# A change to a kernel

A Trainium2 kernel in raw Bass. Each change is traced through the code before it is run; then its result is given, and at the end why.

## The inputs

From the reference program:

~~~python
D_MODEL = 1024
BATCH = 1
SEQ = 512
DEPTH = 2
CONV_WIDTH = 3
HEAD_DIM = 64
N_HEADS = D_MODEL // HEAD_DIM
N_KV_GROUPS = 4
HEADS_PER_GROUP = N_HEADS // N_KV_GROUPS
N_BRANCH = 3
N_KV_SLOTS = 2 * N_BRANCH
CMP_BLOCK = 32
CMP_STRIDE = 16
CMP_HIDDEN = 256
SLC_BLOCK = 64
N_SELECT = 16
WINDOW = 512
Q_BLOCK = 128
FORCE_BONUS = 1000.0
ROPE_THETA = 10000.0
N_GROUPS = 4
EXPERTS_PER_GROUP = 8
N_EXPERTS = N_GROUPS * EXPERTS_PER_GROUP
TOP_K_INNER = 2
D_EXPERT = D_MODEL // 2
DISPATCH_ROWS = 256
RMS_EPS = 1e-6
kernel_name = 'hybrid_shortconv_nsa_hmoe'
_drawn_inputs = setup_inputs
def setup_inputs(seed: int = 0) -> dict:
    key = jax.random.key(seed)
    ks = iter(jax.random.split(key, 32))
    f32 = jnp.float32
    def nrm(shape, scale):
        return jax.random.normal(next(ks), shape, f32) * scale
    d = D_MODEL
    n_a = DEPTH // 2
    n_b = DEPTH - n_a
    gd = N_KV_GROUPS * HEAD_DIM
    qd = N_HEADS * HEAD_DIM
    cin = CMP_BLOCK * HEAD_DIM
    return {
        'x': nrm((BATCH, SEQ, d), 1.0),
        'positions': jnp.tile(jnp.arange(SEQ, dtype=jnp.int32)[None, :], (BATCH, 1)),
        'norm_mix': 1.0 + nrm((DEPTH, d), 0.02),
        'norm_ffn': 1.0 + nrm((DEPTH, d), 0.02),
        'conv_w_in': nrm((n_a, d, 3 * d), d ** -0.5),
        'conv_w': nrm((n_a, CONV_WIDTH, d), CONV_WIDTH ** -0.5),
        'conv_w_out': nrm((n_a, d, d), d ** -0.5),
        'norm_kv': 1.0 + nrm((d,), 0.02),
        'w_kv': nrm((d, N_KV_SLOTS * gd), d ** -0.5),
        'cmp_pos_k': nrm((CMP_BLOCK, HEAD_DIM), 0.1),
        'cmp_w1_k': nrm((cin, CMP_HIDDEN), cin ** -0.5),
        'cmp_w2_k': nrm((CMP_HIDDEN, HEAD_DIM), CMP_HIDDEN ** -0.5),
        'cmp_pos_v': nrm((CMP_BLOCK, HEAD_DIM), 0.1),
        'cmp_w1_v': nrm((cin, CMP_HIDDEN), cin ** -0.5),
        'cmp_w2_v': nrm((CMP_HIDDEN, HEAD_DIM), CMP_HIDDEN ** -0.5),
        'attn_w_in': nrm((n_b, d, qd + N_BRANCH * N_HEADS), d ** -0.5),
        'attn_w_out': nrm((n_b, qd, d), qd ** -0.5),
        'router_group_w': nrm((DEPTH, d, N_GROUPS), d ** -0.5),
        'router_group_b': nrm((DEPTH, N_GROUPS), 0.01),
        'router_expert_w': nrm((DEPTH, d, N_EXPERTS), d ** -0.5),
        'router_expert_b': nrm((DEPTH, N_EXPERTS), 0.01),
        'expert_w_gate': nrm((DEPTH, N_EXPERTS, d, D_EXPERT), d ** -0.5),
        'expert_w_up': nrm((DEPTH, N_EXPERTS, d, D_EXPERT), d ** -0.5),
        'expert_w_down': nrm((DEPTH, N_EXPERTS, D_EXPERT, d), D_EXPERT ** -0.5),
        'norm_final': 1.0 + nrm((d,), 0.02),
    }
def setup_inputs(seed=0):
    import zlib
    import numpy as np
    out = dict(_drawn_inputs(seed))
    spreads = {}
    factors = {'norm_kv': 6.137,
     'cmp_pos_k': 6.974,
     'router_group_b': 24.514,
     'norm_final': 8.478,
     'cmp_pos_v': 6.065}
    for name, (base, spread) in spreads.items():
        noise = np.random.default_rng([zlib.crc32(name.encode()), seed]).standard_normal(out[name].shape)
        drawn = base * np.exp(spread * noise) if base else spread * noise
        out[name] = __import__('jax').numpy.asarray(drawn.astype(out[name].dtype))
    for name, factor in factors.items():
        out[name] = (out[name] * factor).astype(out[name].dtype)
    return out
~~~

## The kernel

This version passes the check below. Parts that the changes do not touch are left out, as marked.

~~~python
from contextlib import ExitStack
import concourse.bass as bass
from concourse import mybir
ALU = mybir.AluOpType
ACT = mybir.ActivationFunctionType
AX = mybir.AxisListType
F32 = mybir.dt.float32
F32R = mybir.dt.float32r
BF16 = mybir.dt.bfloat16
I32 = mybir.dt.int32
U32 = mybir.dt.uint32
P = 128
S = 512
D = 1024
NT = S // P
NK = D // P
EPS = 1e-6
NEG = -1e30
HD = 64
NH = 16
NG = 4
HPG = NH // NG
NBR = 3
CMP = 32
STRIDE = 16
NCMP = (S - CMP) // STRIDE + 1
NBLK = 32
HID = 256
NJ = CMP // 2
SCALE = HD ** -0.5
# ... lines 31 to 33 left out
TWO_PI = (6.28125, 0.0019354820251464844, -1.7484556025237907e-07)
G = 4
EPG = 8
E = G * EPG
F = D // 2
# ... lines 39 to 45 stand in the diff
    def __init__(self, eng, sem, base=0):
        self.eng, self.sem, self.n, self.base = eng, sem, 0, base
    def step(self, ins):
        self.n += 1
        ins.then_inc(self.sem, 1)
        self.eng.wait_ge(self.sem, self.base + self.n)
class Mem:
    pass
def program(nc, a, out):
    with ExitStack() as ctx:
        m = Mem()
        m.a, m.out = a, out
        def sb(name, shape, dt=F32):
            return ctx.enter_context(nc.sbuf_tensor(name, shape, dt))
        def sem(name):
            return ctx.enter_context(nc.semaphore(name))
# ... lines 62 to 64 left out
            return m.stage_sems[-1]
        m.sem = stage_sem
        m.x = sb("x_res", [P, NT, D])
        m.raw = sb("raw", [P, NPIECE, PIECE])
        m.ident = sb("ident", [P, P])
# ... lines 70 to 76 stand in the diff
        m.wts = sb("wts", [P, NT, 2])
# ... lines 78 to 84 stand in the diff
        setup(nc, m)
        conv_mixer(nc, m)
        moe(nc, m, 0)
        combine(nc, m, 0)
        recycle_semaphores(nc, m)
        with ExitStack() as kvctx:
            shared_kv(nc, m, kvctx)
            attention(nc, m)
        moe(nc, m, 1)
        combine(nc, m, 1)
        final_norm(nc, m)
# ... lines 96 to 101 stand in the diff
    nc.clear_and_free_semaphores(m.stage_sems)
    m.stage_sems = []
    nc.all_engine_barrier()
def setup(nc, m):
    filled = m.sem("const_filled")
    m.x_in = [m.sem(f"x_in{t}") for t in range(NT)]
    with nc.Block() as block:
        @block.sync
        def _(sp):
            for t in range(NT):
                sp.dma_start(m.x[:, t, :], m.a["x"][0, t * P:(t + 1) * P, :]).then_inc(m.x_in[t], 16)
        @block.gpsimd
# ... lines 114 to 120 stand in the diff
                               pattern=[[-1, P]], channel_multiplier=1).then_inc(filled, 1)
            pool.affine_select(out=m.before[:], in_=m.ones[:], compare_op=ALU.is_gt, fill=0.0, base=0,
                               pattern=[[1, P]], channel_multiplier=-1).then_inc(filled, 1)
            pool.wait_ge(filled, 5)
            pool.tensor_copy(m.identb[:], m.ident[:]).then_inc(m.ready, 1)
# ... lines 126 to 132 left out
class Norm:
    def __init__(self, m, name, n):
        self.m, self.n = m, n
        self.ms, self.rt = m.sem(name + "_mean"), m.sem(name + "_root")
        self.own, self.xn = m.sem(name + "_own"), m.sem(name + "_normed")
# ... lines 138 to 142 left out
    def vector_stats(self, dve, tmp):
        m, own = self.m, Chain(dve, self.own)
        dve.tensor_scalar(m.ss[:, 4:8], m.ss[:, 0:4], 1.0 / D, EPS, ALU.mult, ALU.add).then_inc(self.ms, 1)
# ... lines 146 to 152 left out
    def vector_normed(self, dve, xn):
        for t in range(NT):
            dve.tensor_scalar(xn[:, t, :], self.m.x[:, t, :], self.m.rstd[:, self.n, t:t + 1], None,
                              ALU.mult).then_inc(self.xn, 1)
    def tensor(self, pe, xn):
        for t in range(NT):
            pe.wait_ge(self.xn, t + 1)
# ... lines 160 to 177 left out
def conv_mixer(nc, m):
# ... lines 179 to 181 left out
    with ExitStack() as ctx:
        def sb(name, shape, dt=F32):
            return ctx.enter_context(nc.sbuf_tensor(name, shape, dt))
# ... lines 185 to 190 left out
        xn = gated.rearrange("p k s -> p (k s)").rearrange("p (t d) -> p t d", t=NT)
# ... lines 192 to 195 left out
        zero = sb("c_zero", [P, D])
        s_zero, s_blank = m.sem("c_zero_set"), m.sem("c_blank_rows")
        nrm = Norm(m, "c", 0)
# ... lines 199 to 203 left out
        block = ctx.enter_context(nc.Block())
        w_in = a["conv_w_in"][0].rearrange("(p k) (c n w) -> n c p k w", k=NK, c=3, w=CW)
        @block.sync
        def _(sp):
# ... lines 208 to 211 left out
                if n >= 2:
                    sp.wait_ge(s_proj, 6 * (n - 1))
                for c in range(3):
                    sp.dma_start(win[:, n % 2, :, c, :], w_in[n, c]).then_inc(s_win[n % 2], 16)
# ... lines 216 to 223 stand in the diff
        @block.scalar
        def _(act):
            junk = y[:].rearrange("p b s -> p (b s)")
            sum_squares(act, m, s_sq, junk, lambda t: act.wait_ge(m.x_in[t], 16))
            nrm.scalar_root(act)
            act.wait_ge(s_gain, 16)
            nrm.evacuate(act, 0, [(hT, gain)])
# ... lines 231 to 237 left out
        def _(dve):
# ... lines 239 to 243 left out
            nrm.vector_stats(dve, tmp[:])
            nrm.vector_normed(dve, xn)
            dve.wait_ge(s_gain, 16)
            nrm.evacuate(dve, 1, [(hT, gain)])
# ... lines 248 to 263 left out
        def _(pe):
            nrm.tensor(pe, xn)
            nrm.wait_hT(pe)
            for j in range(NK):
# ... lines 268 to 271 left out
                for i, c in enumerate((1, 2, 0)):
                    for k in range(NK):
                        mm = pe.matmul(m.ps[3 * (j % 2) + i][:],
                                       win[:, n % 2, k, c, (j % 2) * P:(j % 2 + 1) * P], hT[:, k, :],
                                       start=(k == 0), stop=(k == NK - 1))
                    mm.then_inc(s_proj, 1)
# ... lines 278 to 280 left out
def project_out(pe, m, feats, w, s_o):
    for t in range(NT):
        for h in range(2):
            for k in range(NK):
                mm = pe.matmul(m.ps[2 * t + h][:], feats[:, k, t * P:(t + 1) * P], w[:, k, h * 512:(h + 1) * 512],
                               start=(k == 0), stop=(k == NK - 1))
            mm.then_inc(s_o, 1)
def add_residual(dve, m, s_o, s_res):
    for i in range(2 * NT):
        dve.wait_ge(s_o, i + 1)
        x = m.x[:, i // 2, (i % 2) * 512:(i % 2 + 1) * 512]
        dve.tensor_tensor(x, x, m.ps[i][:], ALU.add).then_inc(s_res, 1)
def piece_src(m, L, q, e):
    name = ("expert_w_gate", "expert_w_up", "expert_w_down")[q // 2]
    w = m.a[name][L]
# ... lines 296 to 299 left out
    return w[e] if isinstance(e, int) else w[bass.ds(e, 1)].rearrange("e p n -> (e p) n")
def prefetch(sp, m, L, slots=(0, 1, 4, 5, 2, 3)):
    piece = {0: 0, 1: 1, 4: 2, 5: 3, 2: 4, 3: 5}
    for slot in slots:
        q = piece[slot]
        sp.dma_start(m.raw[:, slot, :], piece_src(m, L, q, 0)).then_inc(m.load[L][slot], 16)
def router(nc, m, L, w):
    a = m.a
    with ExitStack() as ctx:
        def sb(name, shape, dt=F32):
            return ctx.enter_context(nc.sbuf_tensor(f"r{L}_{name}", shape, dt))
# ... lines 311 to 317 stand in the diff
        bias = sb("bias", [P, NL])
        lg = sb("lg", [P, NT, NL])
        t4 = [sb(f"t4_{i}", [P, NT, G]) for i in range(3)]
        el = sb("el", [P, NT, E])
        t32 = sb("t32", [P, NT, E])
        oh = [sb(f"oh{i}", [P, NT, E]) for i in range(2)]
        both = sb("both", [P, NT, E], BF16)
        c1 = [sb(f"c1_{i}", [P, NT]) for i in range(6)]
        slot = sb("slot", [P, NT, E])
        late = sb("late", [P, NT, E])
        falling = sb("falling", [P, E])
        t28 = sb("t28", [P, E, 8])
        ovn = sb("ovn", [P, E])
# ... lines 331 to 337 stand in the diff
        nrm = Norm(m, f"r{L}", 1 + 2 * L)
# ... lines 339 to 345 stand in the diff
            sp.dma_start(gb[:], a["norm_ffn"][L:L + 1, :].broadcast_to([P, D])).then_inc(s_gb, 16)
            with nc.allow_non_contiguous_dma(reason="router weights are 1% of the bytes"):
                sp.dma_start(wr[:, :, 0:G], a["router_group_w"][L].rearrange("(p k) g -> p k g", k=NK)).then_inc(s_w, 16)
                sp.dma_start(wr[:, :, G:], a["router_expert_w"][L].rearrange("(p k) g -> p k g", k=NK)).then_inc(s_w, 16)
                sp.dma_start(bias[:, 0:G], a["router_group_b"][L:L + 1, :].broadcast_to([P, G])).then_inc(s_w, 16)
                sp.dma_start(bias[:, G:], a["router_expert_b"][L:L + 1, :].broadcast_to([P, E])).then_inc(s_w, 16)
            w.load_second(sp)
        @block.scalar
        def _(act):
            nrm.scalar_root(act)
            nrm.evacuate(act, 0, [(hT, None)])
# ... lines 357 to 362 left out
        def _(pe):
            nrm.tensor(pe, xn)
            nrm.wait_hT(pe)
            pe.wait_ge(s_w, 64)
            for t in range(NT):
                for k in range(NK):
                    mm = pe.matmul(m.ps[0][:, t * NL:(t + 1) * NL], hT[:, k, t * P:(t + 1) * P], wr[:, k, :],
                                   start=(k == 0), stop=(k == NK - 1))
            mm.then_inc(s_lg, 1)
            pe.wait_ge(s_one, 1)
            for t in range(NT):
                for t2 in range(t + 1):
                    mm = pe.matmul(m.ps[1][:, t * E:(t + 1) * E], (m.before if t2 == t else m.ones)[:],
                                   both[:, t2, :], start=(t2 == 0), stop=(t2 == t))
            for t in range(NT):
                mm = pe.matmul(m.ps[1][:, NT * E:(NT + 1) * E], m.ones[:], both[:, t, :],
                               start=(t == 0), stop=(t == NT - 1))
            mm.then_inc(s_rank, 1)
        @block.vector
        def _(dve):
# ... lines 383 to 385 left out
            for t in range(NT):
                dve.scalar_tensor_tensor(out=xn[:, t, :], in0=m.x[:, t, :], scalar=m.rstd[:, nrm.n, t:t + 1],
                                         in1=gb[:], op0=ALU.mult, op1=ALU.mult).then_inc(nrm.xn, 1)
# ... lines 389 to 411 left out
            dve.tensor_tensor(t4[0][:], gl, bc(c1[0][:], G), ALU.subtract).then_inc(s_ge, 1)
# ... lines 413 to 421 left out
            dve.tensor_tensor(both[:], oh[0][:], oh[1][:], ALU.add).then_inc(s_one, 1)
            dve.tensor_tensor(c1[2][:], c1[1][:], c1[0][:], ALU.subtract).then_inc(s_ge, 1)
# ... lines 424 to 430 left out
            own.step(dve.tensor_scalar(base[:, 1, :], base[:, 1, :], float(C), float(C * E - C), ALU.mult, ALU.add))
            own.step(dve.tensor_tensor(base[:, 1, :], base[:, 1, :], base[:, 0, :], ALU.subtract))
            own.step(dve.tensor_scalar(late[:], rank, float(C) - 0.5, None, ALU.is_gt))
            own.step(dve.tensor_tensor(late[:], late[:], base[:, 1, :].unsqueeze(1).broadcast_to([P, NT, E]), ALU.mult))
            own.step(dve.tensor_tensor(slot[:], rank, base[:, 0, :].unsqueeze(1).broadcast_to([P, NT, E]), ALU.add))
            own.step(dve.tensor_tensor(slot[:], slot[:], late[:], ALU.add))
            for k in range(2):
                own.step(dve.tensor_tensor(t32[:], slot[:], oh[k][:], ALU.mult))
                own.step(dve.tensor_reduce(slotf[:, :, k], t32[:], AX.X, ALU.add))
            dve.tensor_copy(m.idx[:], slotf[:]).then_inc(s_slots, 1)
            dve.wait_ge(s_e, 1)
            own.step(dve.tensor_reduce(c1[4][:], t4[1][:], AX.X, ALU.add))
            dve.wait_ge(s_e, 2)
            own.step(dve.tensor_scalar(c1[5][:], c1[3][:], 1.0, None, ALU.add))
# ... lines 445 to 447 left out
            own.step(dve.tensor_tensor(tab[:], inc[0:1, :].unsqueeze(1).broadcast_to([1, N_OVF, E]),
                                       m.iota[0:1, 0:N_OVF].unsqueeze(2).broadcast_to([1, N_OVF, E]), ALU.is_le))
            own.step(dve.memset(tabf[:, 0:1], float(E - 1)))
            own.step(dve.tensor_reduce(tabf[:, 1:], tab[:], AX.X, ALU.add))
            own.step(dve.tensor_scalar(tabf[:], tabf[:], float(E - 1), None, ALU.min))
            own.step(dve.tensor_copy(m.ovf_e[:], tabf[:]))
            own.step(dve.tensor_copy(m.novf[:], inc[0:1, E - 1:E]))
# ... lines 455 to 468 stand in the diff
GATE, DOWN, UP = (0, 1), (2, 3), (4, 5)
HI = ("act", "act", "dve", "act", "dve", "act")
LO = ("dve", "dve", "dve", "pool", "dve", "dve")
class Weights:
    def __init__(self, nc, m, L, ctx):
        self.m, self.L, self.parts = m, L, {}
        self.s_hi = {"act": m.sem(f"w{L}_hi_act"), "dve": m.sem(f"w{L}_hi_dve")}
        self.s_lo = {"dve": m.sem(f"w{L}_lo_dve"), "pool": m.sem(f"w{L}_lo_pool")}
        self.s_used = m.sem(f"w{L}_used")
        self.make_room(nc, ctx, "gate_up", GATE + UP)
    def make_room(self, nc, ctx, name, pieces):
        hi, lo = (ctx.enter_context(nc.sbuf_tensor(f"w{self.L}_{name}_{part}", [P, len(pieces), PIECE], F32R))
                  for part in ("hi", "lo"))
        for n, k in enumerate(pieces):
            self.parts[k] = (hi[:, n, :], lo[:, n, :])
    def made(self, eng, table, c, k, last=False):
        who, first_step = table[k], isinstance(c, int) and c == 0
        down = sum(table[q] == who for q in DOWN)
        before = [q for q in range(k) if not (last and q in GATE) and not (first_step and q in DOWN)]
# ... lines 488 to 490 left out
    def used(self, eng, c, k, last=False):
        if isinstance(c, int) and c < 0 or isinstance(c, int) and c == 0 and k in DOWN:
            return
        if isinstance(c, int) and c == 0:
            eng.wait_ge(self.s_used, {0: 1, 1: 2, 4: 3, 5: 4}[k])
        else:
            eng.wait_ge(self.s_used, c * NPIECE - 2 + k + 1 - (2 if last else 0))
    def split(self, eng, who, c, k, last=False):
        raw, (hi, lo) = self.m.raw[:, k, :], self.parts[k]
        if HI[k] == who:
            may_wait(eng, self.m.load[self.L][k], (c if k in DOWN else c + 1) * 16)
            self.used(eng, c - 1, k)
            h = eng.activation(hi, raw, ACT.Copy) if who == "act" else eng.tensor_copy(hi, raw)
            h.then_inc(self.s_hi[who], 1)
        if LO[k] == who:
            self.made(eng, HI, c, k, last)
            self.used(eng, c - 1, k)
            eng.tensor_tensor(lo, raw, hi.bitcast(F32), ALU.subtract).then_inc(self.s_lo[who], 1)
    def load(self, sp, c, k, q, e):
        self.made(sp, LO, c - 1, k)
        sp.dma_start(self.m.raw[:, k, :], piece_src(self.m, self.L, q, e)).then_inc(self.m.load[self.L][k], 16)
    def split_first(self, eng, who):
        for k in GATE + UP:
            self.split(eng, who, 0, k)
    def load_second(self, sp):
        for k, q in zip(GATE + UP, range(4)):
            self.load(sp, 1, k, q, 1)
def experts(nc, m, L, w):
    with ExitStack() as ctx:
        def sb(name, shape, dt=F32):
            return ctx.enter_context(nc.sbuf_tensor(f"e{L}_{name}", shape, dt))
        def sem(name):
# ... lines 523 to 529 stand in the diff
        gate = sb("gate", [P, FH])
        up = sb("up", [P, FH])
        act_g = sb("act_g", [P, FH])
        hid = sb("hid", [P, FH])
# ... lines 534 to 540 stand in the diff
        s_sum = [sem("gate_sum"), sem("up_sum")]
        s_sg, s_h = sem("silu"), sem("hidden")
        s_ht, s_hhi, s_hlo = sem("h_transposed"), sem("h_hi"), sem("h_lo")
# ... lines 544 to 555 stand in the diff
                made(pe, LO, c, k)
                if b == 0:
                    wait(pe, s_sum[i], c)
                for kk in range(4):
                    for part in range(2):
                        mm = pe.matmul(ps_gu[i][:], xst[:, u, 4 * b + kk, :], w.parts[k][part][:, kk * F:(kk + 1) * F],
                                       start=(b == 0 and kk == 0 and part == 0),
                                       stop=(b == 1 and kk == 3 and part == 1))
                mm.then_inc(s_used, 1)
        def pe_down(pe, c, last=False):
            wait(pe, s_h, c)
            wait(pe, s_hlo, c - 1)
            for k in range(2):
                mm = pe.transpose(ps_h[:, k * P:(k + 1) * P], hid[:, k::2], m.ident[:])
            mm.then_inc(s_ht, 1)
            wait(pe, s_hlo, c)
            wait(pe, s_y, c - 1)
            for h, k in enumerate(DOWN):
                made(pe, LO, c, k, last)
                for kk in range(2):
                    for part in range(2):
                        for n in range(2):
                            mm = pe.matmul(ps_y[n][:], hst[:, kk, h, :],
                                           w.parts[k][part][:, kk * D + n * 512:kk * D + (n + 1) * 512],
                                           start=(h == 0 and kk == 0 and part == 0),
# ... lines 581 to 597 stand in the diff
        def act_part(act, c, i, at, k, last=False):
            used(act, at, k)
            wait(act, s_sum[i], c)
            act.activation(part[0:C, i, :], ps_gu[i][C:H, 0:FH], ACT.Copy)
            act.activation(part[C:H, i, :], ps_gu[i][0:C, FH:F], ACT.Copy).then_inc(s_part[i], 1)
        def act_h_hi(act, c):
            wait(act, s_ht, c)
            used(act, c - 1, DOWN[1])
            act.activation(hst[:, :, :, 0:C], ps_h[:, 0:2 * P].rearrange("p (k h c) -> p k h c", k=2, h=2),
                           ACT.Copy).then_inc(s_hhi, 1)
        def act_y(act, c, last=False):
            used(act, c, DOWN[1], last)
            wait(act, s_y, c - 1)
            for n in range(2):
                act.activation(ypart[:, n * 512:(n + 1) * 512], ps_y[n][C:H, :], ACT.Copy).then_inc(s_yp, 1)
            wait(act, s_y, c)
            act.dma_start(m.slots_y[bass.ds(c * C - C, C), :], yrow[:]).then_inc(s_st, 16)
        def rows_view(c, u):
            return [(b, ps_x[b][:].rearrange("p (k u c) -> p k u c", k=4, u=2)[:, :, u, :],
                     xst[:, u, 4 * b:4 * b + 4, :]) for b in range(2)]
        def act_x_hi(act, c, u):
            wait(act, s_xt, (c // 2 if isinstance(c, int) else c >> 1) + 1)
            used(act, c - 2, UP[1])
            for b, src, dst in rows_view(c, u):
                act.activation(dst[:, :, 0:C], src, ACT.Copy).then_inc(s_xhi, 1)
# ... lines 623 to 637 stand in the diff
                if not (isinstance(c, int) and c == 1):
                    act_y(act, c - 1)
                act_hi(act, c, DOWN[1])
                act_hi(act, c, UP[0])
            act_part(act, c, 0, c, GATE[1])
            if not start:
                act_h_hi(act, c)
            wait(act, s_sum[0], c + 1)
            wait(act, s_h, c)
# ... lines 647 to 653 stand in the diff
                act_hi(act, c, k, True)
            act_h_hi(act, c)
            act_y(act, c - 1)
            act_y(act, c, True)
        split = w.split
        def dve_sum(dve, c, i, dst):
            wait(dve, s_part[i], c + 1)
            wait(dve, (s_sg, s_h)[i], c)
            dve.tensor_tensor(dst[0:C, :], ps_gu[i][0:C, 0:FH], part[0:C, i, :], ALU.add)
            dve.tensor_tensor(dst[C:H, :], ps_gu[i][C:H, FH:F], part[C:H, i, :], ALU.add).then_inc(s_sum[i], 1)
        def dve_hidden(dve, c):
            dve_sum(dve, c - 1, 1, up)
            wait(dve, s_sum[1], c)
            wait(dve, s_sg, c)
            wait(dve, s_ht, c - 1)
            dve.tensor_tensor(hid[:], act_g[:], up[:], ALU.mult).then_inc(s_h, 1)
        def dve_h_lo(dve, c):
            wait(dve, s_hhi, c)
            dve.tensor_tensor(hst[:, :, :, C:H], ps_h[:, 0:2 * P].rearrange("p (k h c) -> p k h c", k=2, h=2),
                              hst[:, :, :, 0:C].bitcast(F32), ALU.subtract).then_inc(s_hlo, 1)
        def dve_y(dve, c):
            wait(dve, s_yp, 2 * c)
            wait(dve, s_st, 16 * c - 16)
            for n in range(2):
# ... lines 678 to 683 stand in the diff
                o = dve.tensor_tensor(dst[:, :, C:H], src, dst[:, :, 0:C].bitcast(F32), ALU.subtract)
            o.then_inc(s_xlo, 1)
# ... lines 686 to 695 stand in the diff
                split(dve, "dve", c, DOWN[0])
            dve_sum(dve, c, 0, gate)
            if not start:
                split(dve, "dve", c, DOWN[1])
# ... lines 700 to 706 stand in the diff
                split(dve, "dve", c, k, True)
# ... lines 708 to 714 stand in the diff
        def pool_tail(pool, c):
            for k in DOWN:
                split(pool, "pool", c, k, True)
            pool.wait_ge(s_st, c * 16)
# ... lines 719 to 726 left out
        def pipeline(eng, step, tail):
# ... lines 728 to 732 left out
            n = eng.value_load(m.novf[0:1, 0:1], min_val=0, max_val=N_OVF)
            with eng.If(0 < n):
                with eng.Fori(0, N_OVF // 4) as quad:
# ... lines 736 to 743 left out
        block = ctx.enter_context(nc.Block())
# ... lines 745 to 774 left out
def combine(nc, m, L):
    with ExitStack() as ctx:
        rows = ctx.enter_context(nc.sbuf_tensor(f"k{L}_rows", [P, NT, 2, D], F32))
        junk = ctx.enter_context(nc.sbuf_tensor(f"k{L}_junk", [P, D], F32))
        s_in = [m.sem(f"k{L}_in{t}") for t in range(NT)]
        s_add, s_sq = m.sem(f"k{L}_added"), m.sem(f"k{L}_squares")
        block = ctx.enter_context(nc.Block())
# ... lines 782 to 785 left out
        def _(pool):
            for t in range(NT):
                for k in range(2):
                    pool.indirect_dma_start(out=rows[:, t, k, :], out_offset=None, in_=m.slots_y[:, :],
                                            in_offset=bass.IndirectOffsetOnAxis(ap=m.idx[:, t, k:k + 1], axis=0)
                                            ).then_inc(s_in[t], 16)
        @block.vector
        def _(dve):
            for t in range(NT):
                dve.wait_ge(s_in[t], 32)
                for k in range(2):
                    dve.scalar_tensor_tensor(out=m.x[:, t, :], in0=rows[:, t, k, :], scalar=m.wts[:, t, k:k + 1],
                                             in1=m.x[:, t, :], op0=ALU.mult, op1=ALU.add).then_inc(s_add, 1)
                    dve.wait_ge(s_add, 2 * t + k + 1)
def final_norm(nc, m):
    with ExitStack() as ctx:
        gb = ctx.enter_context(nc.sbuf_tensor("f_gb", [P, D], F32))
        y = ctx.enter_context(nc.sbuf_tensor("f_y", [P, NT, D], F32))
        tmp = ctx.enter_context(nc.sbuf_tensor("f_tmp", [P, NT], F32))
        nrm = Norm(m, "f", 4)
        s_gb, s_out = m.sem("f_gain_in"), m.sem("f_out")
        block = ctx.enter_context(nc.Block())
        out = m.out.rearrange("b (t p) d -> t p (b d)", p=P)
        @block.sync
        def _(sp):
            sp.dma_start(gb[:], m.a["norm_final"].rearrange("(a d) -> a d", a=1).broadcast_to([P, D])).then_inc(s_gb, 16)
            for t in range(NT):
                sp.wait_ge(nrm.xn, t + 1)
# ... lines 814 to 819 left out
        def _(dve):
            nrm.vector_stats(dve, tmp[:])
            dve.wait_ge(s_gb, 16)
            for t in range(NT):
                dve.scalar_tensor_tensor(out=y[:, t, :], in0=m.x[:, t, :], scalar=m.rstd[:, 4, t:t + 1], in1=gb[:],
                                         op0=ALU.mult, op1=ALU.mult).then_inc(nrm.xn, 1)
N_SHARED = 2
def shared_kv(nc, m, ctx):
    a = m.a
    def keep(name, shape, dt=F32):
        return ctx.enter_context(nc.sbuf_tensor("a_" + name, shape, dt))
# ... lines 831 to 838 left out
    with ExitStack() as both:
        def shared(name, shape):
            return both.enter_context(nc.sbuf_tensor("c2_" + name, shape, F32))
# ... lines 842 to 849 left out
        for stage, letter in ((norm_and_project, "b_"), (compress, "z_")):
            with ExitStack() as tmp:
                def sb(name, shape, dt=F32):
                    return tmp.enter_context(nc.sbuf_tensor(letter + name, shape, dt))
                stage(nc, m, sb, z)
def norm_and_project(nc, m, sb, z):
# ... lines 856 to 868 left out
    xn = m.qr[:].rearrange("p k s -> p (k s)").rearrange("p (t d) -> p t d", t=NT)
# ... lines 870 to 874 left out
    nrm = Norm(m, "b", 2)
    s_gain, s_wg, s_z, s_two, s_pos = m.sem("b_gain_in"), m.sem("b_gate_w_in"), m.sem("b_cmp_in"), m.sem("b_two"), m.sem("b_pos_in")
    s_wk = [m.sem(f"b_wk{i}") for i in range(2)]
    s_wv = m.sem("b_wv_in")
    s_feat, s_tok = m.sem("b_features"), m.sem("b_tokens")
    s_raw, s_swap, s_rot = m.sem("b_raw"), m.sem("b_swapped"), m.sem("b_rotated")
    s_own, s_sin, s_ang, s_perm = m.sem("b_own2"), m.sem("b_sin"), m.sem("b_angles"), m.sem("b_perm")
    s_cv, s_v, s_g, s_ge = m.sem("b_cv"), m.sem("b_v"), m.sem("b_gate"), m.sem("b_gate_exp")
    block_of = nc.Block()
    cols = [("w_kv", 0), ("w_kv", 256), ("w_kv", 512), ("w_kv", 1024)] + [("attn_w_in", 256 * i) for i in range(4)]
    def weight(name, c, n):
        w = a[name] if name == "w_kv" else a[name][0]
        return w.rearrange("(p k) c -> p k c", k=NK)[:, :, c:c + n]
    rotated = list(range(4, NF))
    with block_of as block:
        @block.sync
        def _(sp):
            def feature_weights(n):
                name, c = cols[n]
                sp.dma_start(wk[:, n % 2, :, :], weight(name, c, 256)).then_inc(s_wk[n % 2], 16)
            with nc.allow_non_contiguous_dma(reason="small vectors"):
                sp.dma_start(gain[:, 0, :], a["norm_kv"].rearrange("(p k) -> p k", k=NK)).then_inc(s_gain, 16)
# ... lines 897 to 899 left out
                sp.dma_start(posi[:], a["positions"].broadcast_to([P, S])).then_inc(s_pos, 16)
# ... lines 901 to 906 left out
                for i, c in enumerate("kv"):
# ... lines 908 to 925 left out
        def _(act):
# ... lines 927 to 932 left out
            for i in range(NF):
# ... lines 934 to 936 left out
                else:
                    if i >= 6 and i < 8:
                        act.wait_ge(s_rot, i - 5)
                    dst = raw[:, i % 2, :] if i < 8 else m.q[:, i - 8, :]
                    act.activation(dst, m.ps[i % 4][:], ACT.Copy).then_inc(s_raw, 1)
            for t in range(NT):
                act.wait_ge(s_g, t + 1)
            act.activation(gtmp[:], gtmp[:], ACT.Exp, scale=-1.0).then_inc(s_ge, 1)
        @block.vector
        def _(dve):
# ... lines 947 to 963 left out
            dve.tensor_scalar(a1, a2, -1.0, PI / 2, ALU.mult, ALU.add).then_inc(s_ang, 1)
# ... lines 965 to 974 left out
            def blocks(kind):
                dve.wait_ge(s_tok, NT)
                dve.wait_ge(s_z, 64)
                dve.wait_ge(s_two, kind + 1)
# ... lines 979 to 1016 left out
        def _(pe):
            nrm.tensor(pe, xn)
            nrm.wait_hT(pe)
# ... lines 1020 to 1028 left out
            def token_major():
                pe.wait_ge(s_wv, 32)
                pe.wait_ge(s_wg, 16)
                for t in range(NT):
# ... lines 1033 to 1037 left out
                    for k in range(NK):
                        mm = pe.matmul(m.ps[7][:, 0:NH * NBR], hq[:, k, t * P:(t + 1) * P], wg[:, k, :],
                                       start=(k == 0), stop=(k == NK - 1))
                    mm.then_inc(s_tok, 1)
            for i in range(NF):
# ... lines 1043 to 1047 left out
                for k in range(NK):
                    mm = pe.matmul(m.ps[i % 4][:], wk[:, n % 2, k, (i % 2) * P:(i % 2 + 1) * P], h[:, k, :],
                                   start=(k == 0), stop=(k == NK - 1))
                mm.then_inc(s_feat, 1)
# ... lines 1052 to 1056 left out
def compress(nc, m, sb, z):
    NB = NG * NCMP
# ... lines 1059 to 1065 left out
    with nc.Block() as block:
# ... lines 1067 to 1095 left out
        def _(act):
            for i in range(2):
                act.wait_ge(s_hs, i + 1)
                act.activation(t1[0:NB, i, :], t1[0:NB, i, :], ACT.Tanh, scale=(2 / PI) ** 0.5).then_inc(s_th, 1)
        @block.tensor
        def _(pe):
            pe.wait_ge(m.w1_in, 32)
            for i in range(2):
                for j in range(NJ):
                    mm = pe.matmul(m.ps[i][0:NB, 0:HID], blk[:, i, j].rearrange("p g c -> p (g c)"), w1[i][:, j, :],
                                   start=(j == 0), stop=(j == NJ - 1))
                mm.then_inc(s_hid, 1)
# ... lines 1108 to 1114 left out
            for k in range(2):
                mm = pe.matmul(m.ps[4][0:64, 0:NB], w2[:, 0, k, :], hT[:, 0, k, :], start=(k == 0), stop=(k == 1))
            mm.then_inc(s_out, 1)
            for g in range(NG):
                for k in range(2):
                    mm = pe.matmul(m.ps[5][0:NCMP, g * HD:(g + 1) * HD], hT[:, 1, k, g * NCMP:(g + 1) * NCMP],
                                   w2[:, 1, k, :], start=(k == 0), stop=(k == 1))
            mm.then_inc(s_out, 1)
def attention(nc, m):
    a = m.a
    with ExitStack() as ctx:
        def sb(name, shape, dt=F32):
            return ctx.enter_context(nc.sbuf_tensor("t_" + name, shape, dt))
# ... lines 1128 to 1150 left out
        steps = [(t, g, b) for t in range(NT) for g in range(NG) for b in range(N_SHARED)]
        before = [sum(t + 1 for t, g, b in steps[:i]) for i in range(len(steps) + 1)]
# ... lines 1153 to 1155 left out
        block = ctx.enter_context(nc.Block())
# ... lines 1157 to 1163 left out
        def _(pool):
            pool.memset(zero[:], 0.0).then_inc(s_z, 1)
            pool.wait_ge(s_z, 1)
            pool.affine_select(out=causal[:], in_=zero[:], compare_op=ALU.is_ge, fill=NEG, base=0,
                               pattern=[[-1, P]], channel_multiplier=1).then_inc(s_mask, 1)
            for t in range(NT):
                pool.affine_select(out=cmask[:, t, :], in_=zero[:, 0:NBLK], compare_op=ALU.is_ge, fill=NEG,
                                   base=t * P - (CMP - 1), pattern=[[-STRIDE, NBLK]],
                                   channel_multiplier=1).then_inc(s_mask, 1)
        @block.tensor
        def _(pe):
            def cmp_scores(t):
                if t >= 2:
                    pe.wait_ge(s_cmx, t - 1)
                for head in range(NH):
                    rows = slice(64 * (head % 2), 64 * (head % 2) + 64)
                    mm = pe.matmul(m.ps[2 * (t % 2) + head % 2][:, head // 2 * NBLK:(head // 2 + 1) * NBLK],
                                   m.q[rows, head // 2, t * P:(t + 1) * P], m.kc[rows, head // HPG, :],
                                   start=True, stop=True)
                    if head >= NH - 2:
                        mm.then_inc(s_csc, 1)
# ... lines 1185 to 1192 left out
            def cmp_product(t):
# ... lines 1194 to 1196 left out
                for g in range(NG):
                    for pair in range(2):
                        i = 2 * g + pair
                        mm = pe.matmul(m.ps[6 + i // 4][:, (i % 4) * P:(i % 4 + 1) * P],
                                       m.vc[:, g, pair, :], pcT[:, t % 2, g, :], start=True, stop=True)
                mm.then_inc(s_cpv, 1)
# ... lines 1203 to 1235 left out
            def product(i, half):
# ... lines 1237 to 1240 left out
                for j in half_of(i, half):
                    n = before[i] + j
                    pe.wait_ge(s_prT_lo, n + 1)
                    for p in (prT_hi, prT_lo):
                        mm = pe.matmul(m.ps[6 + o % 2][:], m.v[:, j, b, g, :, :].rearrange("p h d -> p (h d)"),
                                       p[:, i % 2, j, :], start=(b == 0 and j == 0 and p is prT_hi),
                                       stop=(b == N_SHARED - 1 and j == t and p is prT_lo))
                    if j == t:
                        mm.then_inc(s_pv, 1)
# ... lines 1250 to 1258 left out
            pe.wait_ge(s_oT, len(steps) // N_SHARED)
            project_out(pe, m, oT, wout, s_o)
        @block.vector
        def _(dve):
# ... lines 1263 to 1266 left out
            def cmp_shift(t):
# ... lines 1268 to 1277 left out
                dve.tensor_tensor(p, p, per_head(mxs), ALU.subtract).then_inc(s_cmx, 1)
# ... lines 1279 to 1299 left out
            def scale(i):
                t, g, b = steps[i]
                dve.wait_ge(s_ex, HPG * (i + 1))
                own.step(dve.tensor_scalar(sm[:, i % 3, :], sm[:, i % 3, :], 1e-30, None, ALU.max))
                own.step(dve.reciprocal(sm[:, i % 3, :], sm[:, i % 3, :]))
                dve.tensor_tensor(sm[:, i % 3, :], sm[:, i % 3, :], m.gates[:, t, g * HPG:(g + 1) * HPG, 1 + b],
                                  ALU.mult).then_inc(s_factor, 1)
                dve.wait_ge(s_factor, i + 1)
                for h in range(HPG):
                    if h not in BY_ACT:
                        p = pr[:, i % 3, h, 0:(t + 1) * P]
                        dve.tensor_scalar(p, p, sm[:, i % 3, h:h + 1], None, ALU.mult).then_inc(s_scaled[0], 1)
            def low_parts(i, half):
                for j in half_of(i, half):
                    n = before[i] + j
                    dve.wait_ge(s_prT_hi, n + 1)
                    dve.tensor_tensor(prT_lo[:, i % 2, j, :], m.ps[4 + n % 2][:], prT_hi[:, i % 2, j, :].bitcast(F32),
                                      ALU.subtract).then_inc(s_prT_lo, 1)
            def out(o):
# ... lines 1319 to 1321 left out
                for part in range(2):
                    src = m.ps[6 + o % 2][HD * part:HD * part + HD, :].rearrange("p (j two q) -> p j two q", j=2, two=2)
                    for odd in range(2):
                        dst = oT[64 * odd:64 * odd + 64, 2 * g:2 * g + 2, t * P:(t + 1) * P]
                        c = dve.tensor_tensor(dst, src[:, :, odd, :], dst, ALU.add)
                    if part == 0:
                        own.step(c)
                c.then_inc(s_oT, 1)
            for i in range(len(steps) + 3):
                for half in range(2):
                    if i < len(steps):
                        maxima(i, half)
                    if 2 <= i < len(steps) + 2:
                        low_parts(i - 2, half)
                    if half == 0 and 1 <= i <= len(steps):
                        scale(i - 1)
                if i >= 4 and (i - 4) % N_SHARED == 0:
                    out((i - 4) // N_SHARED)
            add_residual(dve, m, s_o, s_res)
        @block.scalar
        def _(act):
            def cmp_exp(t):
                act.wait_ge(s_cmx, t + 1)
                act.activation(pc[:, t % 2, :, :], pc[:, t % 2, :, :], ACT.Exp, scale=SCALE).then_inc(s_cex, 1)
# ... lines 1346 to 1364 left out
            def exps(i, pair):
# ... lines 1366 to 1370 left out
                for h in (2 * pair, 2 * pair + 1):
                    act.activation(pr[:, i % 3, h, 0:n], m.ps[h][:, 0:n], ACT.Exp, bias=mx[:, i % 2, h:h + 1],
                                   scale=SCALE, accum_out=sm[:, i % 3, h:h + 1]).then_inc(s_ex, 1)
            def scale_by_act(i):
                act.wait_ge(s_factor, i + 1)
                for h in BY_ACT:
                    p = pr[:, i % 3, h, 0:(steps[i][0] + 1) * P]
                    act.activation(p, p, ACT.Copy, scale=sm[:, i % 3, h:h + 1]).then_inc(s_scaled[1], 1)
# ... lines 1379 to 1398 left out
def kernel(**inputs):
# ... lines 1400 to 1404 left out
    half = HD // 2
# ... lines 1406 to 1412 left out
~~~

## The check

Each version is built for the chip and then run in the instruction-level simulator with its race detector on. The run must end, and the outputs must be finite and agree with the reference within bounds. A version can fail by a data race, a semaphore race, a deadlock, NaN or inf, wrong values, a read of memory that it has not written, or a refusal by the build. The simulator fills memory that was never written with NaN and refuses most reads of bytes that still belong to an earlier tile.

## Change 1, to the kernel above

~~~diff
--- before.py
+++ after.py
@@ -39,7 +39,7 @@
 KF = F // P
 C = 64
 N_OVF = 2 * S // C
-ROWS = (E + N_OVF + 2) * C
+ROWS = (E + N_OVF) * C
 NPIECE = 6
 PIECE = 2048
 class Chain:
@@ -70,7 +70,7 @@
         m.identb = sb("identb", [P, P], BF16)
         m.before = sb("before", [P, P], BF16)
         m.ones = sb("ones", [P, P], BF16)
-        m.iota = sb("iota", [P, 48])
+        m.iota = sb("iota", [P, P])
         m.ss = sb("ss", [P, 8])
         m.rstd = sb("rstd", [P, 5, NT])
         m.idx = sb("idx", [P, NT, 2], U32)
@@ -78,7 +78,6 @@
         m.novf = sb("novf", [1, 1], I32)
         m.ovf_e = sb("ovf_e", [1, N_OVF + 1], I32)
         m.ps = [ctx.enter_context(nc.psum_tensor(f"ps{i}", [P, 512], F32)) for i in range(8)]
-        m.slots_x = nc.dram_tensor("slots_x", (ROWS, D), F32, kind="Internal").ap()
         m.slots_y = nc.dram_tensor("slots_y", (ROWS, D), F32, kind="Internal").ap()
         m.ready = sem("constants_ready")
         m.load = [[sem(f"load{L}_{q}") for q in range(NPIECE)] for L in range(2)]
@@ -96,6 +95,8 @@
 def moe(nc, m, L):
     with ExitStack() as ctx:
         w = Weights(nc, m, L, ctx)
+        m.xn = ctx.enter_context(nc.sbuf_tensor(f"m{L}_xn", [P, NT, D], F32))
+        m.slot = ctx.enter_context(nc.sbuf_tensor(f"m{L}_slot", [P, NT, 2], F32))
         router(nc, m, L, w)
         experts(nc, m, L, w)
 def recycle_semaphores(nc, m):
@@ -114,7 +115,7 @@
         def _(pool):
             pool.memset(m.ident[:], 0.0).then_inc(filled, 1)
             pool.memset(m.ones[:], 1.0).then_inc(filled, 1)
-            pool.iota(m.iota[:], [[1, 48]], base=0, channel_multiplier=0,
+            pool.iota(m.iota[:], [[1, P]], base=0, channel_multiplier=0,
                       allow_small_or_imprecise_dtypes=True).then_inc(filled, 1)
             pool.wait_ge(filled, 3)
             pool.affine_select(out=m.ident[:], in_=m.ident[:], compare_op=ALU.not_equal, fill=1.0, base=0,
@@ -216,8 +217,7 @@
             sp.dma_start(wout[:], a["conv_w_out"][0].rearrange("(j p) n -> p j n", p=P)).then_inc(s_wout, 16)
             prefetch(sp, m, 0)
             sp.wait_ge(s_zero, 1)
-            blank = [m.slots_x[i * P:(i + 1) * P, :] for i in range(ROWS // P)]
-            blank += [m.slots_y[i * P:(i + 1) * P, :] for i in range(E * C // P, ROWS // P)]
+            blank = [m.slots_y[i * P:(i + 1) * P, :] for i in range(E * C // P, ROWS // P)]
             for rows in blank:
                 sp.dma_start(rows, zero[:]).then_inc(s_blank, 16)
             sp.wait_ge(s_blank, 16 * len(blank))
@@ -311,7 +311,7 @@
         def sem(name):
             return m.sem(f"r{L}_{name}")
         NL = G + E
-        xn = sb("xn", [P, NT, D])
+        xn, slotf = m.xn, m.slot
         hT = sb("hT", [P, NK, S])
         gb = sb("gb", [P, D])
         wr = sb("wr", [P, NK, NL])
@@ -331,7 +331,6 @@
         inc = sb("inc", [P, E])
         onef = sb("onef", [P, E])
         base = sb("base", [P, 2, E])
-        slotf = sb("slotf", [P, NT, 2])
         tab = sb("tab", [1, N_OVF, E])
         tabf = sb("tabf", [1, N_OVF + 1])
         tmp = sb("tmp", [P, NT])
@@ -339,7 +338,7 @@
         s_w, s_gb = sem("weights_in"), sem("gain_in")
         s_lg, s_one, s_rank = sem("logits"), sem("onehot"), sem("ranks")
         s_ge, s_e, s_own = sem("exp_ready"), sem("exp_done"), sem("own2")
-        s_slots, s_rows = sem("slots_ready"), sem("rows_out")
+        s_slots = sem("slots_ready")
         block = ctx.enter_context(nc.Block())
         @block.sync
         def _(sp):
@@ -455,14 +454,6 @@
         @block.gpsimd
         def _(pool):
             w.split_first(pool, "pool")
-            pool.wait_ge(s_slots, 1)
-            pool.wait_ge(nrm.xn, NT)
-            for t in range(NT):
-                for k in range(2):
-                    pool.indirect_dma_start(out=m.slots_x[:, :],
-                                            out_offset=bass.IndirectOffsetOnAxis(ap=m.idx[:, t, k:k + 1], axis=0),
-                                            in_=xn[:, t, :], in_offset=None).then_inc(s_rows, 16)
-            pool.wait_ge(s_rows, 16 * 2 * NT)
 def may_wait(eng, s, v):
     if not isinstance(v, int) or v > 0:
         eng.wait_ge(s, v)
@@ -523,7 +514,8 @@
             return m.sem(f"e{L}_{name}")
         H = 2 * C
         FH = F // 2
-        xrow = sb("xrow", [P, D])
+        pick = sb("pick", [P, NT, H])
+        second = sb("second", [P, NT, H])
         xst = sb("xst", [P, 2, NK, H], F32R)
         w.make_room(nc, ctx, "down", DOWN)
         part = sb("part", [P, 2, FH])
@@ -534,7 +526,7 @@
         hst = sb("hst", [P, 2, 2, H], F32R)
         ypart = sb("ypart", [C, D])
         yrow = sb("yrow", [C, D])
-        s_xl, s_st = sem("x_in"), sem("y_out")
+        s_st, s_eq, s_pick, s_moved = sem("y_out"), sem("slot_equal"), sem("picked"), sem("slot_moved")
         s_xt, s_xhi, s_xlo = sem("x_transposed"), sem("x_hi"), sem("x_lo")
         s_used = w.s_used
         s_part = [sem("gate_part"), sem("up_part")]
@@ -544,12 +536,15 @@
         s_yp, s_y = sem("y_part"), sem("y_sum")
         ps_x, ps_gu, ps_h, ps_y = m.ps[0:2], m.ps[2:4], m.ps[4], m.ps[5:7]
         wait, made, used = may_wait, w.made, w.used
-        def pe_rows(pe, i):
-            wait(pe, s_xl, i * 16 + 16)
+        def pe_rows(pe, i, half):
+            wait(pe, s_pick, i + 1)
             wait(pe, s_xlo, i * 2)
-            for k in range(NK):
-                mm = pe.transpose(ps_x[k // 4][:, (k % 4) * P:(k % 4 + 1) * P], xrow[:, k::NK], m.ident[:])
-            mm.then_inc(s_xt, 1)
+            for k in range(4 * half, 4 * half + 4):
+                for t in range(NT):
+                    mm = pe.matmul(ps_x[k // 4][:, (k % 4) * P:(k % 4 + 1) * P], m.xn[:, t, k::NK], pick[:, t, :],
+                                   start=(t == 0), stop=(t == NT - 1))
+            if half:
+                mm.then_inc(s_xt, 1)
         def pe_gate_up(pe, c, u, i, pieces):
             wait(pe, s_xlo, c + 1)
             for b, k in enumerate(pieces):
@@ -581,17 +576,18 @@
                                            stop=(h == 1 and kk == 1 and part == 1))
                 mm.then_inc(s_used, 1)
         def pe_step(pe, c, u):
-            if isinstance(c, int) and c == 0:
-                pe_rows(pe, 0)
+            start = isinstance(c, int) and c == 0
+            if start:
+                pe_rows(pe, 0, 0)
+                pe_rows(pe, 0, 1)
             pe_gate_up(pe, c, u, 0, GATE)
             if u == 1:
-                pe_rows(pe, (c + 1) // 2 if isinstance(c, int) else (c + 1) >> 1)
-            if not (isinstance(c, int) and c == 0):
+                pe_rows(pe, (c + 1) // 2 if isinstance(c, int) else (c + 1) >> 1, 1)
+            if not start:
                 pe_down(pe, c)
+            if u == 0:
+                pe_rows(pe, 1 if start else (c >> 1) + 1, 0)
             pe_gate_up(pe, c, u, 1, UP)
-        def act_rows_in(act, i):
-            wait(act, s_xt, i)
-            act.dma_start(xrow[:], m.slots_x[bass.ds(i * H, H), :]).then_inc(s_xl, 16)
         def act_hi(act, c, k, last=False):
             if HI[k] == "act":
                 w.split(act, "act", c, k, last)
@@ -623,15 +619,13 @@
         def act_step(act, c, u):
             start = isinstance(c, int) and c == 0
             if start:
-                act_rows_in(act, 0)
-            elif u == 0:
-                act_rows_in(act, (c >> 1) + 1)
-            if start:
                 act_x_hi(act, 0, 0)
-                act_rows_in(act, 1)
+                act_x_hi(act, 1, 1)
             else:
                 for k in GATE:
                     act_hi(act, c, k)
+                if u == 0:
+                    act_x_hi(act, c + 1, 1)
             if not start:
                 act_part(act, c - 1, 1, c - 1, UP[1])
                 act_hi(act, c, DOWN[0])
@@ -647,7 +641,8 @@
             act.activation(act_g[:], gate[:], ACT.Silu).then_inc(s_sg, 1)
             if not start:
                 act_hi(act, c, UP[1])
-            act_x_hi(act, c + 1, 1 - u)
+            if u == 1:
+                act_x_hi(act, c + 1, 0)
         def act_tail(act, c):
             act_part(act, c - 1, 1, c - 1, UP[1])
             for k in DOWN:
@@ -678,6 +673,13 @@
                 o = dve.tensor_tensor(yrow[:, n * 512:(n + 1) * 512], ps_y[n][0:C, :],
                                       ypart[:, n * 512:(n + 1) * 512], ALU.add)
             o.then_inc(s_y, 1)
+        def dve_pick(dve, i):
+            wait(dve, s_xt, i)
+            wait(dve, s_moved, i)
+            slots = m.iota[:].unsqueeze(1).broadcast_to([P, NT, H])
+            for k, dst in enumerate((pick, second)):
+                e = dve.tensor_tensor(dst[:], slots, m.slot[:, :, k:k + 1].broadcast_to([P, NT, H]), ALU.is_equal)
+            e.then_inc(s_eq, 1)
         def dve_x_lo(dve, c, u):
             wait(dve, s_xhi, c * 2 + 2)
             for b, src, dst in rows_view(c, u):
@@ -686,10 +688,17 @@
         def dve_step(dve, c, u):
             start = isinstance(c, int) and c == 0
             if start:
+                dve_pick(dve, 0)
                 dve_x_lo(dve, 0, 0)
+                dve_x_lo(dve, 1, 1)
+                dve_pick(dve, 1)
             else:
+                if u == 0:
+                    dve_pick(dve, (c >> 1) + 1)
                 for k in GATE:
                     split(dve, "dve", c, k)
+                if u == 0:
+                    dve_x_lo(dve, c + 1, 1)
                 if not (isinstance(c, int) and c == 1):
                     dve_y(dve, c - 1)
                 dve_hidden(dve, c)
@@ -700,7 +709,8 @@
                 dve_h_lo(dve, c)
                 for k in UP:
                     split(dve, "dve", c, k)
-            dve_x_lo(dve, c + 1, 1 - u)
+            if u == 1:
+                dve_x_lo(dve, c + 1, 0)
         def dve_tail(dve, c):
             dve_hidden(dve, c)
             for k in DOWN:
@@ -708,7 +718,16 @@
             dve_y(dve, c - 1)
             dve_h_lo(dve, c)
             dve_y(dve, c)
+        def pool_pick(pool, i):
+            wait(pool, s_eq, i + 1)
+            pool.tensor_tensor(pick[:], pick[:], second[:], ALU.add).then_inc(s_pick, 1)
+            pool.tensor_scalar(m.slot[:], m.slot[:], float(H), None, ALU.subtract).then_inc(s_moved, 1)
         def pool_step(pool, c, u):
+            if isinstance(c, int) and c == 0:
+                pool_pick(pool, 0)
+                pool_pick(pool, 1)
+            elif u == 0:
+                pool_pick(pool, (c >> 1) + 1)
             if not (isinstance(c, int) and c == 0):
                 for k in range(NPIECE):
                     split(pool, "pool", c, k)
~~~

### Trace

1. Hunks in order.
- `ROWS` loses two blocks of `C`.
- `m.iota` grows to [P, P], both allocation and fill.
- `slots_x` goes.
- `moe` allocates `m.xn` and `m.slot`.
- The blanking covers only `slots_y`.
- The router aliases `xn, slotf = m.xn, m.slot` and loses its Pool scatter and `s_rows`.
- `experts` swaps `xrow` for `pick` and `second`, and `s_xl` for `s_eq`, `s_pick`, `s_moved`.
- `pe_rows` becomes matmuls in two halves, on banks `ps_x[0]` and `ps_x[1]`.
- The step functions move `act_x_hi` and `dve_x_lo`, and add `dve_pick` and `pool_pick`.

2. Rows. E=32, N_OVF=2*512/64=16, so ROWS=48*64=3072, or 24 tiles of 128. The blanking covers tiles 16 to 23. `act_y` stores at `c * C - C`; 32 experts plus 16 overflow chunks give a last c of 48, so rows 3008 to 3071. The two dropped blocks served the read of one pair ahead, which no longer touches DRAM. A pick for pair 24 matches no slot and produces zeros, so nothing unwritten is read.

3. Space in bytes per partition during `experts`.
- `x_res` 16384 and `raw` 49152: 65536.
- Small persistent tensors, rounded up to 32: ident 512, three bf16 matrices 768, iota 512, and ss, rstd, idx, wts, novf, ovf_e 320. That is 2112, total 67648.
- Gate and up weights, 2*4*8192=65536: 133184.
- `m.xn` 16384 and `m.slot` 32: 149600.
- `pick` and `second` 4096: 153696. `xst` 8192: 161888. Down weights 32768: 194656.
- `part` 2048, four [P, 256] tiles 4096, `hst` 2048: 202848.
- `ypart` and `yrow` 8192: 211040.
The Trainium skill's SBUF page gives about 208 KiB usable, 212992. It fits, with under 2,000 left.

4. Who writes `m.slot` and `m.xn`? The router's `own.step(dve.tensor_reduce(slotf[:, :, k], ...))` fills the first under its alias. The `scalar_tensor_tensor` with `.then_inc(nrm.xn, 1)` fills the second, and PE waited for all four in `nrm.tensor`. The slot step is followed by its own wait. `m.idx` is still copied from `slotf` for `combine`. With the scatter gone, `s_slots` needs no Pool waiter, and `s_rows` disappears whole.

5. Arithmetic. Is the one-hot product the old transpose? The stationary `m.xn[:, t, k::NK]` is [128 tokens, 128 features] and the moving `pick[:, t, :]` is [128 tokens, 128 slots]. The output is [features, slots], as before. The sum over t=0..3 holds at most one nonzero term per slot. `m.slot` starts as absolute indices and drops by H=128 per pair, so pair i compares slot-128i with 0..127, exact in fp32. The two selections of a token are added, and its two experts differ, so no column reaches 2. Empty columns give zero because `m.xn` is finite. All operands are fp32 in SBUF, and Pool never touches PSUM. Each four-matmul group finishes before the next `start` in that bank, so a cleared bit harms no open sum.

6. First trips. `dve_pick(0)` has zero waits and raises `s_eq` to 1. `pool_pick(0)` raises `s_pick` and `s_moved` to 1. PE runs `pe_rows(0, 0)` and `(0, 1)`, and `s_xt`=1. ACT runs `act_x_hi(0, 0)` and `(1, 1)`, both asking `s_xt` 1, so `s_xhi`=4. DVE runs two `dve_x_lo`, so `s_xlo`=2, then `dve_pick(1)` on `s_xt` 1 and `s_moved` 1. PE does GATE 0, then `pe_rows(1, 0)` on `s_pick` 2 and `s_xlo` 2. At c=1 it does `pe_rows(1, 1)`, and `s_xt`=2. That releases `act_x_hi(2, 0)`, whose `used(0, UP[1])` asks 4, reached after UP 0. No cycle.

7. Middle trip, c=2. `dve_pick(2)` asks `s_xt` 2 and `s_moved` 2, both available. ACT's `act_x_hi(3, 1)` asks (3>>1)+1=2 and `s_used` 6-2+5+1=10. PE's pieces through c=1 number 4+6=10. UP 1 needs `s_sum[1]` 1, from `act_part(0, ...)` and `dve_hidden(1)`, both in step 1. Then `dve_x_lo(3, 1)` makes `s_xlo` 4, which `pe_rows(2, 0)` asks after `pe_down(2)`. GATE 3 asks 4 too. No one waits on a later instruction of its waiter.

8. Last trip. c=30 makes pair 16 and c=31 completes it, ready for overflow. With overflow, c=46 makes pair 24, all zero and unused. Part of the loop body in `pipeline` is left out; the counts above depend only on c being consecutive.

9. Reuse of `pick`, `second`, `m.slot`. `dve_pick(i)` overwrites `pick` after `s_xt` i. That follows the second half of PE pair i-1, hence both halves, since TensorE matmuls complete in program order. PE had waited for `s_pick` i, so Pool's read of `second` is over too. Pool's subtraction follows `s_eq`, which sits on the second DVE comparison; `dve_pick(i)` reads after `s_moved` i. Pool's next subtraction sees its own former write through `s_moved`, DVE and `s_eq`, so the page's warning about Q7 cores is met by semaphores.

10. PSUM. Can PE write `ps_x[0]` under a reader? `s_xlo` of 2i means both low parts of pair i-1 are done, and each waited for its two high parts. Closed for writes.

11. Reads on one bank. ACT's `act_x_hi(1, 1)` reads `ps_x[0]` with no wait on `dve_x_lo(0, 0)`, which reads the other columns of that bank. Formerly `act_part` stood between, through `s_sum` and GATE. At c=2 the same gap exists between `dve_x_lo(2, 0)` and `act_x_hi(3, 1)`: `used(1, UP[1])` does not imply `s_xlo` 3. Neither access writes PSUM, and their `xst` destinations are disjoint halves u, so no data depends on the order. The PSUM page says reads colliding with reads raise an error on silicon. Whether this check's detector reports a pair of reads is not shown by the code.

12. Weighing. Values, counts, space and reuse all close. The riskiest new access is the overwrite of `pick` by `dve_pick`, closed by `wait(dve, s_xt, i)`. The one open place is the unordered pair of ACT and DVE reads in a `ps_x` bank; if reported, it would be a bank conflict, met first at step 0. As these are reads only, the forecast is a pass, with that as the main doubt.

Verdict before the run: it passes the check (chance of passing: 62 in 100).

### Result

The version failed with a data race.

~~~text
PsumBankConflict: PSUM bank conflict (core 0): DVE READ(ps0) and the earlier Activation READ(ps0) both use PSUM bank 0, partitions 0-31, and nothing orders them: the earlier instruction is Activation instruction #34 and engine DVE is only synchronized with Activation instructions through #33.
Prior Instruction I-1142 : ACT Activation wait:S[e0_x_transposed]>=1 out=[dt.float32r@e0_xst_set+1024:[[2048, 128], [128, 4], [1, 64]]] in=[dt.float32@ps0_set+64:[[512, 128], [128, 4], [1, 64]], 0, 1, 0] func=ActivationFunctionType.Copy  update:S[e0_x_hi]++1
Current Instruction I-1559 : DVE TensorTensor wait:S[e0_x_hi]>=2 out=[dt.float32r@e0_xst_set+64:[[2048, 128], [128, 4], [1, 64]]] in=[dt.float32@ps0_set:[[512, 128], [128, 4], [1, 64]], dt.float32@e0_xst_set:[[2048, 128], [128, 4], [1, 64]]] op=AluOpType.subtract 
~~~

## Trying a fix

Step 11 found this pair: Activation #34, I-1142, is `act_x_hi(act, 1, 1)` reading `ps0` from column 64; I-1559 is `dve_x_lo(dve, 0, 0)` reading columns from 0. `act_x_hi` must wait for every earlier low part, covering chunks 1 and 3 alike.

~~~diff
--- before.py
+++ after.py
@@ -614,4 +614,5 @@
         def act_x_hi(act, c, u):
             wait(act, s_xt, (c // 2 if isinstance(c, int) else c >> 1) + 1)
+            wait(act, s_xlo, c)
             used(act, c - 2, UP[1])
             for b, src, dst in rows_view(c, u):
~~~

Chunk c's high parts now follow low part c-1, and its own low part already follows both high parts, so the readers alternate. For c=1, `dve_x_lo(0, 0)` needs only `s_xhi` 2. For c=3, low part 2 is issued at the end of DVE step 1, before its step 2, so no cycle forms. Even chunks had the order through PE. Space is unchanged; a fault in later steps, hidden so far, is the remaining risk. Chance of passing: 84 in 100.

The patched version passed the check.

The run confirms that `wait(act, s_xlo, c)` removes the reported conflict and that none follows it; the patched version was not run on a chip. The patch cures the fault at chunk 1 and at later odd chunks by one line; for the later ones the count by `c` rests on consecutive chunk numbers in `pipeline`, part of which is left out. It gives up any overlap of a u=1 high copy with the u=0 low part, even across the two `ps_x` banks. For even chunks the wait adds nothing, since `s_xt` already implies it.

## Why change 1 failed

The rule is on the Trainium skill's PSUM page: ScalarE and VectorE reading one bank and quadrant together raise `PSUM_COLLISION`, and colliding reads mostly return wrong data. A chip is open to this fault where the two reads overlap in time; that was not run. Before the change, `act_x_hi(act, c + 1, 1 - u)` came after `wait(act, s_sum[0], c + 1)`, and DVE raised that count in `dve_sum(dve, c, 0, gate)`, after `dve_x_lo` of chunk c.

The trace in hindsight. Step 11 found the exact pair, then went wrong in judging it. "Neither access writes PSUM" is true, and so is the disjointness of the `xst` halves, but "no data depends on the order" does not follow from them. The same step cited the page that says such reads collide, and that page adds that colliding reads mostly return wrong data. Step 12 then discounted the pair "As these are reads only", though the printed code left it unordered.

Step 10 closed only the writes.

Step 11 reports the same gap at c=2. `used(1, UP[1])` asks `s_used` 10, the end of UP 1, while PE needs `s_xlo` 3 only for GATE 2, so the gap is real. The patched version closes it too, with `wait(act, s_xlo, c)` at 3. Step 7 gives only the counts, which hold.

To carry over. When a change moves a ScalarE or VectorE read of a PSUM bank, look for a semaphore path that puts it wholly before or wholly after each access by another engine to the same bank and quadrant. One direction is enough for each pair; disjoint columns and the absence of a write do not make a pair safe.
